# A change to a kernel

A Trainium2 kernel in Tile for eight cores. Each change is traced through the code before it is run; then its result is given, and at the end why.

## The inputs

From the reference program:

~~~python
D_MODEL = 1024
BATCH = 1
SEQ = 512
DEPTH = 2
D_MIX = D_MODEL
RET_HEADS = 8
RET_DK = 64
RET_DV = 64
RET_CHUNK = 128
ROPE_BASE = 10000.0
NSA_HEADS = 8
NSA_KV_HEADS = 2
NSA_GROUP = NSA_HEADS // NSA_KV_HEADS
NSA_DH = 64
CMP_BLOCK = 32
CMP_STRIDE = 16
CMP_HIDDEN = 4 * NSA_DH
SLC_BLOCK = 64
SLC_TOPN = 16
WINDOW = 512
Q_BLOCK = 128
D_FF = 2816
CONV_WIDTH = 3
RMS_EPS = 1e-6
SEL_FORCE = 1e3
NEG_INF = -1e30
IN_SPLITS = (RET_HEADS * RET_DK, RET_HEADS * RET_DK, RET_HEADS * RET_DV, RET_HEADS * RET_DV, NSA_HEADS * NSA_DH, 6 * NSA_KV_HEADS * NSA_DH, 3 * NSA_HEADS)
IN_COLS = 2 * RET_HEADS * RET_DK + 2 * RET_HEADS * RET_DV + NSA_HEADS * NSA_DH + 6 * NSA_KV_HEADS * NSA_DH + 3 * NSA_HEADS
kernel_name = 'hybrid_retnet_nsa_convffn_sandwich'
_drawn_inputs = setup_float32
def setup_float32(seed: int = 0) -> dict:
    key = jax.random.key(0)
    ks = jax.random.split(key, 24)
    nrm = lambda k, shape, s: jax.random.normal(k, shape, jnp.float32) * s
    gain = lambda k: 1.0 + 0.05 * jax.random.normal(k, (DEPTH, D_MODEL), jnp.float32)
    L = CMP_BLOCK * NSA_DH
    return {
        'x': nrm(ks[0], (BATCH, SEQ, D_MODEL), 1.0),
        'ln_mix_pre': gain(ks[1]),
        'ln_mix_post': gain(ks[2]),
        'ln_ffn_pre': gain(ks[3]),
        'ln_ffn_post': gain(ks[4]),
        'w_in': nrm(ks[5], (DEPTH, D_MODEL, IN_COLS), D_MODEL ** -0.5),
        'w_out': nrm(ks[6], (DEPTH, D_MIX, D_MODEL), D_MIX ** -0.5),
        'cmp_k_pos': nrm(ks[7], (DEPTH, CMP_BLOCK, NSA_DH), 0.1),
        'cmp_k_w1': nrm(ks[8], (DEPTH, L, CMP_HIDDEN), L ** -0.5),
        'cmp_k_b1': nrm(ks[9], (DEPTH, CMP_HIDDEN), 0.01),
        'cmp_k_w2': nrm(ks[10], (DEPTH, CMP_HIDDEN, NSA_DH), CMP_HIDDEN ** -0.5),
        'cmp_k_b2': nrm(ks[11], (DEPTH, NSA_DH), 0.01),
        'cmp_v_pos': nrm(ks[12], (DEPTH, CMP_BLOCK, NSA_DH), 0.1),
        'cmp_v_w1': nrm(ks[13], (DEPTH, L, CMP_HIDDEN), L ** -0.5),
        'cmp_v_b1': nrm(ks[14], (DEPTH, CMP_HIDDEN), 0.01),
        'cmp_v_w2': nrm(ks[15], (DEPTH, CMP_HIDDEN, NSA_DH), CMP_HIDDEN ** -0.5),
        'cmp_v_b2': nrm(ks[16], (DEPTH, NSA_DH), 0.01),
        'ffn_w_up': nrm(ks[17], (DEPTH, D_MODEL, 2 * D_FF), D_MODEL ** -0.5),
        'ffn_conv_w': nrm(ks[18], (DEPTH, CONV_WIDTH, 2 * D_FF), CONV_WIDTH ** -0.5),
        'ffn_conv_b': nrm(ks[19], (DEPTH, 2 * D_FF), 0.01),
        'ffn_w_down': nrm(ks[20], (DEPTH, D_FF, D_MODEL), D_FF ** -0.5),
    }
def setup_float32(seed=0):
    import zlib
    import numpy as np
    out = dict(_drawn_inputs(seed))
    spreads = {}
    factors = {'cmp_k_pos': 6.716,
     'cmp_k_b1': 64.0,
     'cmp_k_b2': 64.0,
     'cmp_v_b1': 8.0,
     'cmp_v_b2': 4.471,
     'ffn_conv_b': 4.197}
    for name, (base, spread) in spreads.items():
        noise = np.random.default_rng([zlib.crc32(name.encode()), seed]).standard_normal(out[name].shape)
        drawn = base * np.exp(spread * noise) if base else spread * noise
        out[name] = jnp.asarray(drawn.astype(out[name].dtype))
    for name, factor in factors.items():
        out[name] = (out[name] * factor).astype(out[name].dtype)
    return out
def setup_inputs():
    return {k: jnp.asarray(v).astype(jnp.bfloat16) for k, v in setup_float32(0).items()}
~~~

## The kernel

This version passes the check below. Parts that the changes do not touch are left out, as marked.

~~~python
import ml_dtypes
import numpy as np
import concourse.bass as bass
from concourse import mybir
BF = mybir.dt.bfloat16
F32 = mybir.dt.float32
ACT = mybir.ActivationFunctionType
ALU = mybir.AluOpType
AX = mybir.AxisListType
D = 1024
T = 512
EPS = 1e-6
NEG = -1e30
LNEXP = "natural_log_exp_and_others"
GELU = "gelu_apprx_tanh_and_others"
# ... lines 16 to 35 stand in the diff
    return {"x": (None, ("core_a", "core_b", "hbm"), None)}
def host_tables():
    half = 32
    inv = 1.0 / (10000.0 ** np.linspace(0.0, 1.0, half))
    ang = inv[:, None] * np.arange(T)[None, :]
    c64 = np.concatenate([np.cos(ang), np.cos(ang)], 0)
    s64 = np.concatenate([-np.sin(ang), np.sin(ang)], 0)
    lg = np.log(1.0 - 2.0 ** (-5.0 - np.arange(8)))[:, None, None]
    up, down = np.exp(lg * np.arange(T)), 0.125 * np.exp(-lg * np.arange(T))
    rope = np.stack([np.concatenate([a * up, a * down], 1) for a in (c64[None], s64[None])], 2)
    ident = np.eye(128)
    perm = np.zeros((128, 128))
    for m in range(128):
        base, d = (m // 64) * 64, m % 64
        perm[base + (d + 32) % 64, m] = 1.0
    p = np.arange(128)
    cmask = np.where(p[None, :] > p[:, None], NEG, 0.0)
    c = np.arange(31)
    t = np.arange(4)[None, :, None] * 128 + p[:, None, None]
    kmask = np.where(c[None, None, :] * 16 + 31 <= t, 0.0, NEG).reshape(128, 124)
    kmask_t = np.zeros((128, T))
    kmask_t[0:31] = np.where(c[:, None] * 16 + 31 <= np.arange(T)[None, :], 0.0, NEG)
    ones = np.ones((128, 128))
# ... lines 59 to 65 stand in the diff
    nc = tc.nc
    G = [list(range(8))]
    first_h, rope_h, small_h = host_tables()
    first_d = nc.inline_tensor(first_h, name="first_tab")
    rope_d = nc.inline_tensor(rope_h, name="rope_tab")
    small_d = nc.inline_tensor(small_h, name="small_tab")
    SYNC = mybir.DependencyInfo(mybir.DependencyClass.Sync, mybir.DependencyReason.DATA)
    with (
        tc.sbuf_pool(name="cst", bufs=1) as cst,
# ... lines 75 to 77 left out
        tc.psum_pool(name="ps", bufs=6) as ps,
        tc.psum_pool(name="pa", bufs=1) as pacc,
    ):
        gate = [None]
        def ld(out, in_, eng=None):
            i = (eng or nc.sync).dma_start(out=out, in_=in_)
            if gate[0] is not None:
                tc.add_manual_dep(i.ins, gate[0].ins.name, SYNC, reason="load gate")
            return i
        def big(name="big"):
            return ps.tile([128, T], F32, tag="big", name=name)
        def mm(out, lhsT, rhs, start, stop, **kw):
            return nc.tensor.matmul(out, lhsT=lhsT, rhs=rhs, start=start, stop=stop, **kw)
        xt = act.tile([64, D], BF, name="xt")
        ld(out=xt[:], in_=ins["x"][0, :, :])
        first = cst.tile([128, 256], BF, name="first")
        nc.scalar.dma_start(out=first[:], in_=first_d[:, :])
        ident, ones = first[:, 0:128], first[:, 128:256]
        stag0 = cst.tile([16, 128], BF, name="stag0")
        ld(out=stag0[:], in_=ins["ln_mix_pre"][:, :].rearrange("l (f p) -> (l f) p", p=128))
        pid = nc.sync.partition_id()
        h64 = pid * 64
        g64 = (pid // 4) * 64
        staga = cst.tile([64, 128], BF, name="staga")
        stagp = cst.tile([64, 128], BF, name="stagp")
        stagc = cst.tile([8, 2, 352], BF, name="stagc")
        b2row = cst.tile([1, 2, 64], BF, name="b2row")
# ... lines 105 to 117 stand in the diff
                ld(out=stagc[0:6, av, :], in_=ins["ffn_conv_w"][:, :, bass.ds(c0, 352)].rearrange("l j c -> (l j) c"))
                ld(out=stagc[6:8, av, :], in_=ins["ffn_conv_b"][:, bass.ds(c0, 352)])
        def load_win(l, part):
            if part == 0:
                win[l] = wts.tile([128, 8, 708], BF, name=f"win{l}")
            w = win[l]
            src = ins["w_in"][l].rearrange("(k p) n -> p k n", p=128)
            def sec(dst, col, n=64):
                ld(out=w[:, :, dst : dst + n], in_=src[:, :, bass.ds(col, n)])
# ... lines 127 to 141 left out
        def load_w1(l, part):
            if part == 0:
                w1s[l] = wts.tile([128, 32, 256], BF, tag="w1", name="w1"), wts.tile([128, 2, 2, 64], BF, tag=f"w2{l}", name=f"w2{l}")
            w1, w2 = w1s[l]
            for q in (2 * part, 2 * part + 1):
                for a, nm in enumerate(["k", "v"]):
                    src = ins[f"cmp_{nm}_w1"][l].rearrange("(s d) h -> d s h", d=64)
                    ld(out=w1[64 * a : 64 * a + 64, 8 * q : 8 * q + 8, :], in_=src[:, 8 * q : 8 * q + 8, :])
            if part:
                for a, nm in enumerate(["k", "v"]):
                    ld(out=w2[:, a, :, :], in_=ins[f"cmp_{nm}_w2"][l].rearrange("(c p) d -> p c d", p=128))
        def load_wo(l):
            w = wts.tile([128, 8, D], BF, tag="wo", name=f"wo{l}")
            for q in range(4):
                for a in range(2):
                    src = ins["w_out"][l, 512 * a : 512 * a + 512, :].rearrange("(r p) n -> p r n", p=64)
                    ld(out=w[64 * a : 64 * a + 64, 2 * q : 2 * q + 2, :], in_=src[:, 2 * q : 2 * q + 2, :])
            return w
        def load_wu(l):
            w = wts.tile([128, 8, 704], BF, tag="wu", name="wu")
            src = ins["ffn_w_up"][l].rearrange("(k p) n -> p k n", p=128)
            for kh in range(2):
                for av in range(2):
                    ld(out=w[:, 4 * kh : 4 * kh + 4, 352 * av : 352 * av + 352], in_=src[:, 4 * kh : 4 * kh + 4, bass.ds(pid * 352 + 2816 * av, 352)])
            return w
        def load_wd(l):
            w = wts.tile([128, 3, D], BF, tag="wd", name="wd")
            src = ins["ffn_w_down"][l]
            for i in range(3):
                ld(out=w[0 : MI[i], i, :], in_=src[bass.ds(pid * 352 + 128 * i, MI[i]), :])
# ... lines 172 to 174 left out
        eps = cst.tile([128, 1], F32, name="eps")
        nc.vector.memset(eps[:], EPS)
        one = cst.tile([128, 1], F32, name="one")
        nc.vector.memset(one[:], 1.0)
        def table(set_name, after=None):
            if after is None:
                return nc.scalar.preload_act_table_set(set_name)
            with tc.issue_after(after.ins):
# ... lines 183 to 185 left out
        xps = ps.tile([128, 8, 64], BF, tag="big", name="xps")
        for f in range(8):
            nc.tensor.transpose(xps[:, f, :], xt[:, 128 * f : 128 * f + 128], ident[0:64, 0:64])
        nc.vector.tensor_copy(x[:], xps[:])
        p0 = ps.tile([128, 16], BF, tag="big", name="pr0_ps")
# ... lines 191 to 193 left out
        pr = cst.tile([128, 128], F32, name="pr")
# ... lines 195 to 209 left out
        def square_x():
            sqs = []
            for a in range(2):
                sq = rot.tile([128, 4, 64], BF, tag=f"sq{a}", bufs=1, name="sq")
                nc.scalar.activation(sq[:], x[:, 4 * a : 4 * a + 4, :], ACT.Square)
                sqs.append(sq)
            return sqs
        def square_sum(sqs):
            ss = ps.tile([128, 64], F32, tag="big", name="ss")
            for f in range(8):
                last = mm(ss[:], ones, sqs[f // 4][:, f % 4, :], f == 0, f == 7)
            return ss, last
        def square_copy(ss):
            sxx = rot.tile([128, 3, 64], F32, tag="sxx", bufs=1, name="sxx")
            nc.vector.tensor_copy(sxx[:, 2, :], ss[:])
            return sxx
        def sum_squares():
            ss, last = square_sum(square_x())
            return ss, square_copy(ss), last
        def scaled_x(l, j):
            xg = rot.tile([128, 8, 64], F32, tag="xg", bufs=1, name="xg")
            for a in range(2):
                nc.gpsimd.tensor_tensor(xg[:, 4 * a : 4 * a + 4, :], x[:, 4 * a : 4 * a + 4, :], gain(l, j, a), op=ALU.mult)
            return xg
        def warm(after, n=15, rhs=None):
# ... lines 235 to 240 left out
        def gather(pre, rs):
            hT = [rot.tile([128, 4, 64], BF, tag=f"hT{a}", name=f"hT{a}") for a in range(2)]
            ev = [rot.tile([128, 8, 2, 64], BF, tag=f"ev{a}", name=f"ev{a}") for a in range(4)]
            with tc.collective(replica_groups=G, shared_outs=[e[:] for e in ev], sems=4) as cc:
                for a in range(2):
                    hi = nc.vector.tensor_tensor(hT[a][:], pre[:, 4 * a : 4 * a + 4, :], bc4(rs), op=ALU.mult)
# ... lines 247 to 254 left out
                for q in range(4):
                    cc.wait_inc(cc.sems[q], 16, acquire=[ev[q][:]])
            return ev, hi
        def mid_norm(l, j, ln, jn, parts, xg, sxx, split):
            mg = rot.tile([128, 8, 64], BF, tag="mg", bufs=1, name="mg")
            mgg = rot.tile([128, 8, 64], BF, tag="mgg", bufs=1, name="mgg")
            sm = ps.tile([128, 64], F32, tag="big", name="sm")
            sx = ps.tile([128, 2, 64], F32, tag="big", name="sx")
# ... lines 263 to 278 left out
            def weigh(a):
                f0, nf = split[a]
                nc.vector.scalar_tensor_tensor(p1[a][:, 0:nf, 0, :], mg[:, fsl(a), :], 2.0, x[:, fsl(a), :], op0=ALU.mult, op1=ALU.mult)
                nc.gpsimd.tensor_tensor(mgg[:, fsl(a), :], mg[:, fsl(a), :], gain_of(ln, jn, *split[a]), op=ALU.mult)
# ... lines 283 to 289 left out
            with tc.manual_schedule(engines={nc.vector.engine, nc.scalar.engine, nc.gpsimd.engine}):
# ... lines 291 to 311 left out
                nc.vector.tensor_tensor(p1[2][:, 0 : split[2][1], 1, :], mg[:, fsl(2), :], mg[:, fsl(2), :], op=ALU.mult)
                last = sums(2)
                lnv = root(rs1[:, 0, :], sm[:])
                with tc.issue_after(tab.ins):
                    nc.scalar.activation(rs1[:, 1, :], lnv[:], ACT.Exp, scale=-1.0)
                warm(last)
                def hp_mul(eng, f0, nf):
                    fs = slice(f0, f0 + nf)
                    eng.tensor_tensor(hp[:, fs, :], mgg[:, fs, :], rs1[:, 0, :].unsqueeze(1).to_broadcast([128, nf, 64]), op=ALU.mult)
                def hp_add(eng, f0, nf):
                    fs = slice(f0, f0 + nf)
                    eng.tensor_tensor(hp[:, fs, :], hp[:, fs, :], xg[:, fs, :], op=ALU.add)
                hp_mul(nc.gpsimd, 4, 4)
                hp_add(nc.gpsimd, 4, 4)
                nc.vector.tensor_tensor(sxx[:, 0:2, :], sx[:], rs1[:], op=ALU.mult)
                hp_mul(nc.vector, 0, 2)
                nc.vector.tensor_reduce(t[:], sxx[:].rearrange("p a t -> p t a"), axis=AX.X, op=ALU.add)
# ... lines 329 to 332 left out
                ev, hi = gather(hp, rs2)
                for a in range(2):
                    fs = slice(4 * a, 4 * a + 4)
                    nc.vector.tensor_tensor(mg[:, fs, :], mg[:, fs, :], rs1[:, 0, :].unsqueeze(1).to_broadcast([128, 4, 64]), op=ALU.mult)
                    nc.vector.tensor_tensor(x[:, fs, :], x[:, fs, :], mg[:, fs, :], op=ALU.add)
            return ev, hi
        PARTS = ((0, 4), (4, 3), (7, 1))
        DPARTS = ((0, 4), (4, 2), (6, 2))
        def acc_parts(nm, split):
            pools = ((pacc, "pa0"), (pacc, "pa1"), (ps, "big"))
            return [pool.tile([128, nf, 64], F32, tag=tg, name=f"{nm}{a}") for a, ((f0, nf), (pool, tg)) in enumerate(zip(split, pools))]
        xg = scaled_x(0, 0)
        ss, sxx, last = sum_squares()
        warm(last, 12, first[:, 0:256])
        rs = rot.tile([128, 64], BF, tag="rs", name="rs")
        root(rs[:], ss[:])
        ev, hi = gather(xg, rs)
        for l in range(2):
            gate[0] = hi
# ... lines 352 to 359 stand in the diff
                load_win(0, 2)
                rope = cst.tile([128, 2, T], BF, name="rope")
                ld(out=rope[:], in_=rope_d[bass.ds(pid * 128, 128), :].rearrange("p (a t) -> p a t", a=2))
                load_w1(0, 0)
                load_w1(0, 1)
                wo[l] = load_wo(l)
                load_conv()
            W = win[l]
            W1, W2 = w1s[l]
            g1 = None
            def hk(k):
                return ev[k // 2][:, :, k % 2, :]
            t3, t2, t4 = big("t3"), big("t2"), big("t4")
# ... lines 373 to 390 stand in the diff
                gate[0] = g1
                wo[l] = load_wo(l)
                wu[l] = load_wu(l)
                wd[l] = load_wd(l)
            nq = act.tile([128, T], BF, tag="nq", name="nq")
            ksw = act.tile([128, T], BF, tag="ksw", name="ksw")
            blk = act.tile([128, 32, 31], BF, tag="blk", name="blk")
            V = {}
# ... lines 399 to 409 left out
            sdo = act.tile([128, T], BF, tag="sdo", name="sdo")
            sdp = act.tile([128, 256], BF, tag="sdp", name="sdp")
            silu = act.tile([128, 4, 64], BF, tag="silu", name="silu")
            qr = act.tile([64, T], BF, tag="qr", name="qr")
            kr = act.tile([64, T], BF, tag="kr", name="kr")
            qk = act.tile([128, T], BF, tag="qk", name="qk")
            pct = act.tile([32, T], BF, tag="pct", name="pct")
# ... lines 417 to 420 left out
            y = act.tile([128, T], BF, tag="y", name="y")
            ub = act.tile([128, 258], F32, tag="ub", name="ub")
            nms, sds, pTs, obs = {}, {}, {}, {}
# ... lines 424 to 427 left out
            def x_xg():
                V["xg"] = scaled_x(l, 2)
            def x_sq():
                V["sq"] = square_x()
            def x_mm():
# ... lines 433 to 439 stand in the diff
                        blk[:, 16 * s1 : 16 * s1 + 16, :],
                        t3[:].rearrange("p (c s) -> p s c", s=16)[:, :, s1 : s1 + 31],
                        pr[:, c0 : c0 + 16].unsqueeze(2).to_broadcast([128, 16, 31]),
                        op=ALU.add,
                    )
            def tm_mm(m):
                tm = V["tm", m] = big("tm")
                for k in range(8):
                    for j in range(2):
                        mm(tm[64 * j : 64 * j + 64, 0:259], ev[k // 2][:, 2 * m + j, k % 2, :], W[:, k, 448:707], k == 0, k == 7)
            def tm_evac(m):
                tm = V["tm", m]
                nc.scalar.copy(vsw[:, m, :, 0:64], tm[:, 0:128].rearrange("p (b d) -> p b d", b=2))
                nc.scalar.copy(vt[:, m, 0:131], tm[:, 128:259])
            def rm_mm(m):
                n = 128 * (m + 1)
                qsl = slice(128 * m, 128 * m + 128)
                sp = V["sp", m] = [big("s0"), big("s1")]
# ... lines 458 to 465 stand in the diff
                    nm = nms[m, b] = rot.tile([128, 1], BF, tag=f"nm{b}", bufs=4, name="nm")
                    nc.vector.tensor_reduce(nm[:], V["sp", m][b][:, 0:n], axis=AX.X, op=ALU.max, negate=True)
            def rope_mm():
                V["sw"] = big("sw")
                mm(V["sw"][:], perm, qk[:], True, True)
            def rope_qc():
                V["qc"] = act.tile([128, T], BF, tag="qc", name="qc")
                nc.gpsimd.tensor_tensor(V["qc"][:], qk[:], rope[:, 0, :], op=ALU.mult)
            def rope_qs():
                V["qs"] = act.tile([128, T], BF, tag="qs", name="qs")
                nc.vector.tensor_tensor(V["qs"][:], V["sw"][:], rope[:, 1, :], op=ALU.mult)
            def rope_q():
                nc.vector.tensor_tensor(qr[:], V["qc"][0:64, :], V["qs"][0:64, :], op=ALU.add)
            def rope_k():
                nc.vector.tensor_tensor(kr[:], V["qc"][64:128, :], V["qs"][64:128, :], op=ALU.add)
            def cmp_mm():
                ck, cv = V["ck"], V["cv"] = big("ck"), big("cv")
# ... lines 483 to 486 left out
            def gelu_in():
                for a, src in enumerate([V["ck"], V["cv"]]):
                    c0 = 4 * a + 2 * l
                    nc.vector.tensor_tensor(
                        hf[:, a, :, :], src[:, 0:64].rearrange("p (h c) -> p h c", c=32)[:, :, 0:31],
                        pr[:, c0 : c0 + 2].unsqueeze(2).to_broadcast([128, 2, 31]), op=ALU.add,
                    )
                nc.vector.tensor_tensor(hu[:], hf[:], hf[:], op=ALU.mult)
                nc.vector.tensor_scalar(hu[:], hu[:], 0.044715, 1.0, op0=ALU.mult, op1=ALU.add)
                nc.vector.tensor_tensor(hu[:], hu[:], hf[:], op=ALU.mult)
            def gelu_sig():
                nc.scalar.activation(hu[:], hu[:], ACT.Exp, scale=-2.0 * float(np.sqrt(2.0 / np.pi)))
                nc.scalar.activation(hu[:], hu[:], ACT.Ln, bias=one[:])
                nc.scalar.activation(hu[:], hu[:], ACT.Exp, scale=-1.0)
            def gelu_out():
                nc.vector.tensor_tensor(hkv[:], hu[:], hf[:], op=ALU.mult)
            def kv_mm():
                kcp, vcp = V["kcp"], V["vcp"] = big("kcp"), big("vcp")
                for hc in range(2):
                    mm(kcp[0:64, 0:31], W2[:, 0, hc, :], hkv[:, 0, hc, 0:31], hc == 0, hc == 1)
                mm(vcp[0:31, 0:64], ones[0:1, 0:31], b2row[0:1, l, :], True, False)
                for hc in range(2):
                    mm(vcp[0:31, 0:64], hkv[:, 1, hc, 0:31], W2[:, 1, hc, :], False, hc == 1)
            def kv_evac():
                nc.vector.tensor_scalar(kcT[:, 0:31], V["kcp"][0:64, 0:31], pr[0:64, 8 + l : 9 + l], None, op0=ALU.add)
                nc.vector.tensor_copy(vc[0:31, 0:64], V["vcp"][0:31, 0:64])
            def sc_mm():
                scp = V["scp"] = big("scp")
                mm(scp[:, 0:124], ident, kmask, True, False)
                for m in range(4):
                    mm(scp[:, 31 * m : 31 * m + 31], nq[0:64, 128 * m : 128 * m + 128], kcT[:, 0:31], False, m == 3)
            def sct_mm():
                sct = V["sct"] = big("sct")
                mm(sct[0:31, :], kcT[:, 0:31], nq[0:64, :], True, False)
                mm(sct[0:31, :], ident[0:31, 0:31], kmask_t, False, False)
            def sc_max():
                mx = rot.tile([128, 4], F32, tag="mx", name="mx")
                nc.vector.tensor_reduce(mx[:], V["scp"][:, 0:124].rearrange("p (m c) -> p m c", c=31), axis=AX.X, op=ALU.max)
                nc.vector.tensor_scalar(nmc[:], mx[:], -5e29, -1.0, op0=ALU.max, op1=ALU.mult)
            def sc_sub():
                for m in range(4):
                    mm(V["sct"][0:31, 128 * m : 128 * m + 128], nmc[:, m : m + 1].to_broadcast([128, 31]), ident, False, m == 3)
            def sc_exp():
                nc.scalar.activation(pct[0:31, :], V["sct"][0:31, :], ACT.Exp)
            def oc_mm():
                oc = V["oc"] = big("oc")[:, 0:260].rearrange("p (m d) -> p m d", d=65)
                for m in range(4):
                    mm(oc[:, m, :], pct[0:31, 128 * m : 128 * m + 128], vc[0:31, :], True, True)
            def oc_div():
                rc = rot.tile([128, 4], F32, tag="rcc", name="rcc")
                nc.vector.scalar_tensor_tensor(rc[:], V["oc"][:, :, 64], 1e-30, eg1[:, :, 0], op0=ALU.max, op1=ALU.mult)
                nc.vector.reciprocal(rc[:], rc[:])
                nc.vector.tensor_tensor(obc[:], V["oc"][:, :, 0:64], rc[:].unsqueeze(2).to_broadcast([128, 4, 64]), op=ALU.mult)
            def gate_eg():
                nc.scalar.activation(eg[:], vt[:, :, 64:131], ACT.Exp, scale=-1.0)
            def gate_e1():
                nc.gpsimd.tensor_scalar(eg1[:], eg[:, :, 64:67], 1.0, None, op0=ALU.add)
            def gate_sg():
                nc.scalar.activation(sg[:], eg[:, :, 0:64], ACT.Ln, bias=one[:])
                nc.scalar.activation(sg[:], sg[:], ACT.Exp, scale=-1.0)
            def gate_silu():
                nc.gpsimd.tensor_tensor(silu[:], sg[:], vt[:, :, 64:128], op=ALU.mult)
            def rd_mm():
                st = V["rd"] = big("rd")
                for kb in range(4):
                    c = slice(128 * kb, 128 * kb + 128)
                    mm(st[:, c], kr[:, c], qr[:, c], True, True)
            def ro1_mm():
                st = V["ro1"] = big("ro1")
                mm(st[:, 0:384], kr[:, 0:128], qr[:, 128:T], True, True)
                mm(st[:, 384:T], kr[:, 256:384], qr[:, 384:T], True, True)
            def ro2_mm():
                st = V["ro2"] = big("ro2")
                mm(st[:, 0:256], kr[:, 128:256], qr[:, 256:T], True, True)
            def rd_mul():
                nc.vector.tensor_tensor(
                    sdd[:], V["rd"][:].rearrange("p (k q) -> p k q", q=128), tri.unsqueeze(1).to_broadcast([128, 4, 128]), op=ALU.mult
                )
            def ro1_cp():
                nc.scalar.copy(sdo[:], V["ro1"][:])
            def ro2_cp():
# ... lines 568 to 573 left out
            def ro_mm():
# ... lines 575 to 578 left out
            def ro_sq():
                nc.scalar.activation(rsq[:], V["ro"][:], ACT.Square)
            def ro_gate():
                nc.vector.tensor_tensor(og[:], V["ro"][:], silu[:], op=ALU.mult)
            def ro_red():
                V["rss"] = rot.tile([128, 4], F32, tag="rss", name="rss")
                nc.vector.tensor_reduce(V["rss"][:], rsq[:], axis=AX.X, op=ALU.add)
            def ro_rs():
# ... lines 587 to 589 left out
            def ro_norm():
                nc.gpsimd.tensor_tensor(og[:], og[:], V["rss"][:].unsqueeze(2).to_broadcast([128, 4, 64]), op=ALU.mult)
            def pr_mm(m):
                n = 128 * (m + 1)
                qsl = slice(128 * m, 128 * m + 128)
                st = V["st", m] = [big("st0"), big("st1")]
                for kb in range(m + 1):
                    for b in range(2):
                        rb = slice(64 * b, 64 * b + 64)
                        mm(st[b][:, 128 * kb : 128 * kb + 128], ksw[rb, 128 * kb : 128 * kb + 128], nq[rb, qsl], kb == 0, False)
                for b in range(2):
                    mm(st[b][:, 128 * m : n], ident, cmask_t, False, False)
                    mm(
                        st[b][:, 0:n].rearrange("p (k q) -> p k q", q=128),
                        nms[m, b][:, 0:1].to_broadcast([128, 128]),
                        ident.unsqueeze(1).to_broadcast([128, m + 1, 128]),
                        False, True,
                    )
            def pr_exp(m):
                n = 128 * (m + 1)
                pTs[m] = [rot.tile([128, T], BF, tag=f"p{b}", bufs=4, name="p") for b in range(2)]
                for b in range(2):
                    nc.scalar.activation(pTs[m][b][:, 0:n], V["st", m][b][:, 0:n], ACT.Exp)
            def v_mm(m):
                oa = V["oa", m] = pacc.tile([128, 2, 65], F32, tag=f"pa{m % 2}", name="oa")
                for b in range(2):
                    for kb in range(m + 1):
                        mm(oa[:, b, :], pTs[m][b][:, 128 * kb : 128 * kb + 128], vsw[:, kb, b, :], kb == 0, kb == m)
            def v_div(m):
                oa = V["oa", m]
                rc = rot.tile([128, 2], F32, tag="rc", name="rc")
                nc.vector.scalar_tensor_tensor(rc[:], oa[:, :, 64], 1e-30, eg1[:, m, 1:3], op0=ALU.max, op1=ALU.mult)
                nc.vector.reciprocal(rc[:], rc[:])
                ob = obs[m] = rot.tile([128, 2, 64], BF, tag="ob", bufs=4, name="ob")
                nc.vector.tensor_tensor(ob[:], oa[:, :, 0:64], rc[:].unsqueeze(2).to_broadcast([128, 2, 64]), op=ALU.mult)
            def y_mm(half):
                ms = (2 * half, 2 * half + 1)
                yp = big("yp")
                for k, m in enumerate(ms):
                    c = slice(128 * k, 128 * k + 128)
                    mm(yp[0:64, c], og[:, m, :], ident, True, True)
                    mm(yp[64:128, c], obc[:, m, :], ident, True, False)
                    for b in range(2):
                        last = mm(yp[64:128, c], obs[m][:, b, :], ident, False, b == 1)
                V["y", half], V["last"] = yp, last
            def t1_mm():
                fm(t1, 320, range(8))
            def qk_cp():
                nc.scalar.copy(qk[:], t1[:])
            def y_cp(half):
                if half:
                    nc.scalar.copy(y[:, 256:512], V["y", 1][:, 0:256])
                else:
# ... lines 643 to 655 stand in the diff
                    gate_eg, gate_e1, gate_sg, gate_silu, rd_mm, ro1_mm, ro2_mm, rd_mul, ro1_cp, ro2_cp, ro_mm, ro_sq, ro_gate,
                    ro_red, ro_rs, ro_norm, pr_mm, pr_exp, v_mm, v_div, y_mm, y_cp, t1_mm, qk_cp,
                )}
                for name in ORDER[l].split():
# ... lines 660 to 666 stand in the diff
            with tc.collective(replica_groups=G, shared_outs=[yall[:]], sems=1) as cc:
                cc.remote_dma_broadcast_einops(
                    yall[:], y[:].rearrange("p (s t) -> p s t", s=8), remote_sem=cc.sems[0], rearrange="R p S t -> S p R t"
                )
                cc.wait_inc(cc.sems[0], 16, acquire=[yall[:]])
            mix = acc_parts("mix", PARTS)
            for a, (f0, nf) in enumerate(PARTS):
                for f in range(nf):
                    for r in range(8):
                        g0 = mm(mix[a][:, f, :], wo[l][:, r, 128 * (f0 + f) : 128 * (f0 + f) + 128], yall[:, r, :], r == 0, r == 7)
                        if a == 0 and f == 0 and r == 0:
                            gate[0] = g0
            if l == 0:
                wu[0] = load_wu(0)
            ev, hi = mid_norm(l, 1, l, 2, mix, xg, sxx, PARTS)
            U = wu[l]
            if l == 1:
                gb = cst.tile([128, 2, 256], BF, name="gb")
                for h in range(2):
                    nc.scalar.dma_start(
                        out=gb[64 * h : 64 * h + 64, :, :].rearrange("p a c -> p (a c)"),
                        in_=ins["ln_ffn_post"][1:2, 512 * h : 512 * h + 512].to_broadcast([64, 512]),
                    )
            gt = [rot.tile([MI[i], T], BF, tag=f"g{i}", bufs=1, name="g") for i in range(3)]
            ga = [rot.tile([128, T], BF, tag=f"ga{i % 2}", bufs=1, name="ga") for i in range(3)]
# ... lines 692 to 695 left out
            def cw(st, j):
                c = 8 * st + 3 * l + j
                return prc[:, c : c + 1]
            def cb_(st):
                return prc[:, 8 * st + 6 + l : 8 * st + 7 + l]
            def up(p, col, ks):
                for k in ks:
                    g0 = mm(p[:], U[:, k, col : col + 128], ev[k // 2][:, :, k % 2, :], k == 0, k == 7)
                return g0
            def up_half(p, ks):
                for k in ks:
                    for h, col in enumerate([608, 256]):
                        mm(p[64 * h : 64 * h + 64, :], U[:, k, col : col + 64], ev[k // 2][:, :, k % 2, :], k == 0, k == 7)
            def up_small(p, ks):
                for k in ks:
                    for h, col in enumerate([672, 320]):
                        for b in range(2):
                            r = 64 * h + 32 * b
                            mm(p[r : r + 32, 0:256], U[:, k, col : col + 32], ev[k // 2][:, 4 * b : 4 * b + 4, k % 2, :], k == 0, k == 7, tile_position=(0, r))
            def conv_act(p, st):
                ca = rot.tile([128, T], F32, tag=f"ca{st % 2}", name="ca")
                nc.scalar.activation(ca[:], p[:], ACT.Identity, bias=cb_(st), scale=cw(st, 2))
                return ca
            def conv_dve(p, st, ca):
                cb = rot.tile([128, T], BF, tag=f"cb{st % 2}", name="cb")
                nc.vector.scalar_tensor_tensor(ca[:, 1:T], p[:, 0 : T - 1], cw(st, 1), ca[:, 1:T], op0=ALU.mult, op1=ALU.add)
                nc.vector.scalar_tensor_tensor(cb[:, 2:T], p[:, 0 : T - 2], cw(st, 0), ca[:, 2:T], op0=ALU.mult, op1=ALU.add)
# ... lines 723 to 726 left out
            def prologue():
                if l == 0:
                    pt = big("prc_ps")
                    for st, (h, av, c, n) in enumerate(((0, 0, 0, 128), (0, 1, 0, 128), (0, 0, 128, 128), (0, 1, 128, 128), (0, 1, 256, 64), (0, 1, 320, 32))):
                        mm(pt[0:n, 8 * st : 8 * st + 8], stagc[:, av, c : c + n], ident[0:8, 0:8], True, True)
                    mm(pt[64:128, 32:40], stagc[:, 0, 256:320], ident[0:8, 0:8], True, True)
                    for r, av in ((32, 1), (64, 0), (96, 0)):
                        mm(pt[r : r + 32, 40:48], stagc[:, av, 320:352], ident[0:8, 0:8], True, True, tile_position=(0, r))
# ... lines 735 to 741 stand in the diff
                return None, None
            def x_tok():
                xps = big("xtok_ps")
                for f in range(4):
                    for a, part in enumerate([xh, xl]):
                        for h in range(2):
                            mm(xps[64 * h : 64 * h + 64, 128 * f : 128 * f + 128], part[:, 4 * h + f, :], ident, f == 0 and a == 0, f == 3 and a == 1)
                nc.scalar.copy(xtok[:].rearrange("p a c -> p (a c)"), xps[:])
# ... lines 750 to 760 left out
            def down(f, i):
                if i == 0:
                    dps[f] = pacc.tile([128, T], F32, tag=f"pa{f}", name="dp") if f < 2 else big("dp")
                    if f == 7:
                        dps[8] = big("dq")
                mi = MI[i]
                q, u = f // 2, f % 2
                for half in range(2):
                    dt = dps[7 + half] if f == 7 else dps[f]
                    st, sp = i == 0 and (half == 0 or f == 7), i == 2 and (half == 1 or f == 7)
                    if l == 0:
                        if f < 7 and half:
                            continue
                        c = slice(256 * half, 256 * half + 256) if f == 7 else slice(0, T)
                        mm(dt[:, c], wd[l][0:mi, i, 128 * f : 128 * f + 128], gs[i][:, c], i == 0, i == 2)
                        continue
                    for s4 in (2 * half, 2 * half + 1):
                        c = 64 * (4 * u + s4)
                        for h in range(2):
                            mm(
# ... lines 781 to 783 left out
                                st and s4 % 2 == 0, sp and s4 % 2 == 1,
                            )
            def send(f, cc):
# ... lines 787 to 793 left out
                if f == 7:
                    h = 4 if l == 0 else 256
                    sl = (lambda t, c: t[:, c, :]) if l == 0 else (lambda t, c: t[:, c])
                    nc.vector.tensor_copy(sl(dst, slice(0, h)), sl(src, slice(0, h)))
                    nc.scalar.copy(sl(dst, slice(h, 2 * h)), sl(src2, slice(h, 2 * h)))
# ... lines 799 to 812 left out
            ):
                prologue()
                a0, a1, sm_ = big("a0"), big("a1"), big("sm")
                for ks in ([0, 1], [2, 3], [4, 5, 6, 7]):
                    g0 = up(a0, 0, ks)
                    if l == 0 and ks[0] == 0:
                        gate[0] = g0
# ... lines 820 to 822 left out
                        load_win(1, 2)
                        load_w1(1, 0)
                    up(a1, 352, ks)
                    if ks[0] != 2:
                        up_small(sm_, ks if ks[0] == 0 else range(2, 8))
# ... lines 828 to 834 stand in the diff
                cv0 = conv_dve(a0, 0, ca0)
                cv1 = conv_dve(a1, 1, ca1)
                nc.scalar.copy(ub[:, 2:258], sm_[:, 0:256])
                for h in range(2):
                    nc.scalar.copy(ub[64 * h + 32 : 64 * h + 64, 0:2], sm_[64 * h : 64 * h + 32, 254:256])
                nc.scalar.activation(cas[:], sm_[:, 0:256], ACT.Identity, bias=cb_(5), scale=cw(5, 2))
                nc.scalar.activation(ub1[:], ub[:, 1:257], ACT.Copy, scale=cw(5, 1))
                nc.scalar.activation(ub0[:], ub[:, 0:256], ACT.Copy, scale=cw(5, 0))
                b0, b1 = big("b0"), big("b1")
                up(b0, 128, range(8))
                gelu(ga[0][:], cv0[:])
                nc.gpsimd.tensor_tensor(cas[:], cas[:], ub1[:], op=ALU.add)
# ... lines 847 to 854 stand in the diff
                up_half(c0, range(8))
                gelu(gas[:], cbs[64:128, :])
                ca1 = conv_act(b1, 3)
                for b in range(2):
                    r = slice(32 * b, 32 * b + 32)
                    nc.gpsimd.tensor_tensor(gt[2][64:96, 256 * b : 256 * b + 256], gas[r, :], cbs[r, :], op=ALU.mult)
                gelu(ga[1][:], cv0[:])
                cv1 = conv_dve(b1, 3, ca1)
                nc.vector.tensor_tensor(gt[1][:], ga[1][:], cv1[:], op=ALU.mult)
# ... lines 864 to 867 left out
                nc.vector.tensor_tensor(gt[2][0:64, :], ga[2][0:64, :], cv0[0:64, :], op=ALU.mult)
# ... lines 869 to 872 left out
                    down(f, 0)
                    down(f, 1)
                for f in range(8):
                    if f == 7:
                        down(f, 0)
# ... lines 878 to 883 stand in the diff
                dn = acc_parts("dn", DPARTS)
                for q, (f, n) in enumerate(piece):
                    a = 0 if f < 4 else 1 if f < 6 else 2
                    f0, nf = DPARTS[a]
                    for r in range(8):
                        mm(dn[a][:, f - f0 : f - f0 + n, :], ident, drcv[q][:, r, :, :], r == 0 and f == f0, r == 7 and f + n == f0 + nf)
                ev, hi = mid_norm(0, 3, 1, 0, dn, xg, sxx, DPARTS)
        dn = [
            pool.tile([128, 128 * n], F32, tag=tg, name=f"dnt{a}")
            for a, (n, pool, tg) in enumerate([(2, pacc, "pa0"), (1, pacc, "pa1"), (1, ps, "big")])
        ]
        cols = [slice(0, 256), slice(256, 384), slice(384, 512)]
# ... lines 896 to 903 left out
        with tc.manual_schedule(engines={nc.tensor.engine, nc.vector.engine, nc.scalar.engine}):
            ss = ps.tile([128, 1], F32, tag="big", name="ssf")
            scratch = big("scratch")
            for a in range(3):
                for q in ([0, 1], [2], [3])[a]:
                    for r in range(8):
                        c = 128 * (q % 2) if a == 0 else 0
                        mm(dn[a][:, c : c + 128], ident, drcv[q][:, r, :, :].rearrange("p f t -> p (f t)"), r == 0 and c == 0, r == 7 and q != 0)
                if a == 1:
                    for _ in range(3):
                        mm(scratch[:], ident, small[:, 0:T], True, True)
                nc.scalar.activation(junk[:, cols[a]], dn[a][:], ACT.Square, accum_out=ssp[:, a : a + 1])
                nc.vector.tensor_tensor(md[:, cols[a]], dn[a][:], gbf[:, cols[a]], op=ALU.mult)
            for a in range(3):
                mm(ss[:], foldf[:], ssp[:, a : a + 1], a == 0, a == 2)
            with tc.issue_after(tab.ins):
                nc.scalar.activation(rs[:], ss[:], ACT.Ln, bias=eps[:], scale=1.0 / D)
                nc.scalar.activation(rs[:], rs[:], ACT.Exp, scale=-0.5)
            with tc.collective(replica_groups=G, shared_outs=[o[:] for o in oall], sems=4) as cc:
                for b in range(4):
                    c = slice(128 * b, 128 * b + 128)
                    nc.vector.scalar_tensor_tensor(oo[b][:], md[:, c], rs[:], xtf[:, c], op0=ALU.mult, op1=ALU.add)
# ... lines 926 to 935 left out
~~~

## The check

Each version is built for the chip and then run in the instruction-level simulator with its race detector on. The run must end, and the outputs must be finite and agree with the reference within bounds. A version can fail by a data race, a semaphore race, a deadlock, NaN or inf, wrong values, a read of memory that it has not written, or a refusal by the build. The simulator fills memory that was never written with NaN and refuses most reads of bytes that still belong to an earlier tile. Tile gives a tile its slot at its first write; tiles of one tag take their slots in the order in which the code first writes them, while other ready work may be reordered; a deadlock over slots is found when the kernel is built. The race detector takes semaphore waits and drains, with what follows from them, as order. Queue order serves between TensorE's matmuls and transposes, except in the row-tile case below; on another engine it does not order a compute instruction's write after an earlier compute instruction's read, whatever the distance. It also counts as data races, when nothing orders them, two engines on one PSUM bank and 32-partition quadrant, reads included; two matmuls from different row tiles of one tiling mode into one bank and quadrant; and two Pool instructions in which different Q7 cores both read or both write the same 16 partitions, the cores being counted from each operand's start partition. A wait on an engine's compute instruction covers its earlier compute instructions. Most reads of SBUF or PSUM bytes last written under another tensor's name are refused, padding included.

## Change 1, to the kernel above

~~~diff
--- before.py
+++ after.py
@@ -16,20 +16,20 @@
 MI = [128, 128, 96]
 ORDER = [
     """
-    rm_mm:3 x_xg blk_add t1_mm rm_red:3 rm_mm:1 qk_cp tm_mm:1 rm_red:1 rope_qc rope_mm tm_mm:2 rope_qs
-    rope_k pr_mm:3 rope_q tm_evac:2 tm_evac:1 tm_mm:3 pr_exp:3 ro1_mm tm_evac:3 rd_mm ro2_mm tm_mm:0
-    rd_mul ro2_cp ro1_cp cmp_mm tm_evac:0 gate_eg gate_sg v_mm:3 gelu_in rm_mm:2 gate_silu rm_mm:0 ro_mm
-    gate_e1 rm_red:2 gelu_sig pr_mm:1 rm_red:0 pr_mm:2 ro_sq gelu_out pr_exp:1 ro_gate kv_mm ro_red
-    pr_exp:2 kv_evac v_div:3 ro_rs sc_mm sct_mm sc_max ro_norm v_mm:1 sc_sub v_div:1 v_mm:2 sc_exp
-    pr_mm:0 v_div:2 pr_exp:0 oc_mm v_mm:0 oc_div v_div:0 y_mm:1 y_mm:0 y_cp:1 y_cp:0
+    t1_mm blk_add tm_mm:3 qk_cp rope_qc rope_mm tm_evac:3 tm_mm:2 rope_qs x_xg rope_q tm_mm:0 rope_k
+    tm_evac:2 ro1_mm tm_evac:0 ro2_mm rm_mm:2 ro1_cp tm_mm:1 rm_red:2 ro2_cp rm_mm:1 tm_evac:1 rm_mm:3
+    rm_red:1 rd_mm gate_eg rm_red:3 gate_sg gate_e1 cmp_mm gate_silu rd_mul ro_mm gelu_in rm_mm:0 pr_mm:3
+    ro_gate gelu_sig pr_mm:1 rm_red:0 pr_exp:3 gelu_out kv_mm pr_exp:1 v_mm:3 kv_evac pr_mm:0 ro_sq
+    v_div:3 sc_mm pr_exp:0 sct_mm sc_max ro_red v_mm:0 v_mm:1 sc_sub v_div:0 ro_rs pr_mm:2 v_div:1 sc_exp
+    ro_norm pr_exp:2 oc_mm oc_div v_mm:2 v_div:2 y_mm:0 y_mm:1 y_cp:0 y_cp:1
     """,
     """
-    x_xg rm_mm:3 x_sq blk_add t1_mm rm_red:3 cmp_mm qk_cp rope_qc tm_mm:1 gelu_in rope_mm tm_evac:1
-    tm_mm:0 rope_qs gelu_sig rope_k tm_mm:2 rope_q tm_evac:0 gelu_out rd_mm tm_evac:2 kv_mm rd_mul ro2_mm
-    tm_mm:3 ro2_cp kv_evac rm_mm:1 tm_evac:3 rm_mm:2 rm_red:1 ro1_mm gate_eg sc_mm rm_red:2 gate_sg
-    gate_e1 pr_mm:3 ro1_cp sc_max gate_silu sct_mm pr_exp:3 rm_mm:0 ro_mm rm_red:0 sc_sub ro_sq ro_gate
-    pr_mm:2 sc_exp ro_red oc_mm pr_exp:2 v_mm:3 oc_div pr_mm:1 v_mm:2 v_div:3 pr_exp:1 ro_rs v_div:2
-    v_mm:1 pr_mm:0 v_div:1 x_mm ro_norm pr_exp:0 x_cp v_mm:0 y_mm:1 v_div:0 y_cp:1 y_mm:0 y_cp:0
+    t1_mm blk_add x_sq tm_mm:1 qk_cp rope_qc rm_mm:1 tm_evac:1 cmp_mm rm_red:1 rope_mm gelu_in rm_mm:3
+    tm_mm:3 rope_qs gelu_sig tm_mm:0 rope_q rm_red:3 tm_evac:3 tm_mm:2 tm_evac:0 gelu_out rope_k kv_mm
+    tm_evac:2 ro2_mm ro1_mm kv_evac ro2_cp rm_mm:2 ro1_cp sc_mm rm_red:2 gate_eg pr_mm:3 gate_sg gate_e1
+    sc_max rd_mm sct_mm pr_exp:3 rd_mul gate_silu sc_sub rm_mm:0 sc_exp pr_mm:2 rm_red:0 oc_mm pr_exp:2
+    ro_mm oc_div pr_mm:0 v_mm:3 ro_sq ro_gate pr_mm:1 pr_exp:0 ro_red v_mm:0 v_div:3 pr_exp:1 ro_rs
+    v_div:0 v_mm:1 v_div:1 ro_norm v_mm:2 v_div:2 x_xg y_mm:0 y_mm:1 y_cp:0 y_cp:1
     """,
 ]
 def input_shard_spec():
@@ -59,7 +59,8 @@
     first = np.concatenate([ident, ones], 1)
     fold = np.tile(np.eye(64), (2, 2))
     tri = np.where(p[None, :] >= p[:, None], 1.0, 0.0)
-    small = np.concatenate([perm, cmask, cmask.T, kmask_t, kmask, fold, tri], 1)
+    halves = [np.tile(t[64 * a : 64 * a + 64], (2, 1)) for t in (ident, cmask) for a in range(2)]
+    small = np.concatenate([perm, cmask, cmask.T, kmask_t, kmask, fold, tri] + halves, 1)
     bf = ml_dtypes.bfloat16
     return first.astype(bf), rope.reshape(8 * 128, 2 * T).astype(bf), small.astype(bf)
 def kernel(tc, ins, outs):
@@ -105,13 +106,13 @@
         nc.gpsimd.memset(staga[:], 0.0)
         def load_small():
             for a, nm in enumerate(["cmp_k_pos", "cmp_v_pos"]):
-                ld(stagp[:, 64 * a : 64 * a + 64], ins[nm][:, :, :].rearrange("l s d -> (l s) d"), nc.scalar)
+                ld(stagp[:, 64 * a : 64 * a + 64], ins[nm][:, :, :].rearrange("l s d -> (l s) d"), nc.gpsimd)
             for a, nm in enumerate(["cmp_k_b1", "cmp_v_b1"]):
-                ld(staga[4 * a : 4 * a + 4, :], ins[nm][:, :].rearrange("l (f p) -> (l f) p", p=128), nc.scalar)
-            ld(staga[8:10, 0:64], ins["cmp_k_b2"][:, :], nc.scalar)
-            ld(b2row[0:1, :, :], ins["cmp_v_b2"][:, :].unsqueeze(0), nc.scalar)
+                ld(staga[4 * a : 4 * a + 4, :], ins[nm][:, :].rearrange("l (f p) -> (l f) p", p=128), nc.gpsimd)
+            ld(staga[8:10, 0:64], ins["cmp_k_b2"][:, :], nc.gpsimd)
+            ld(b2row[0:1, :, :], ins["cmp_v_b2"][:, :].unsqueeze(0), nc.gpsimd)
             for j, nm in enumerate(["ln_mix_post", "ln_ffn_pre", "ln_ffn_post"]):
-                ld(staga[16 + 16 * j : 32 + 16 * j, :], ins[nm][:, :].rearrange("l (f p) -> (l f) p", p=128), nc.scalar)
+                ld(staga[16 + 16 * j : 32 + 16 * j, :], ins[nm][:, :].rearrange("l (f p) -> (l f) p", p=128), nc.gpsimd)
         def load_conv():
             for av in range(2):
                 c0 = pid * 352 + av * 2816
@@ -352,8 +353,9 @@
             if l == 0:
                 load_win(0, 1)
                 load_small()
-                small = cst.tile([128, 4 * 128 + T + 252], BF, name="small")
+                small = cst.tile([128, 8 * 128 + T + 252], BF, name="small")
                 ld(out=small[:], in_=small_d[:, :])
+                halves = small[:, 764 + T : 1276 + T].rearrange("p (j c) -> p j c", c=128)
                 fold, tri = small[:, 508 + T : 636 + T], small[:, 636 + T : 764 + T]
                 perm, cmask, cmask_t = small[:, 0:128], small[:, 128:256], small[:, 256:384]
                 kmask_t, kmask = small[0:31, 384 : 384 + T], small[:, 384 + T : 508 + T]
@@ -373,18 +375,18 @@
             def fm(ps_t, cols, ks):
                 for k in ks:
                     mm(ps_t[:], W[:, k, cols : cols + 128], hk(k), k == 0, k == 7)
-            def fm_dup(ps_t, cols, ks):
+            def fm_split(ps_t, cols, ks):
                 nonlocal g1
                 for k in ks:
-                    first_mm = g1 is None
-                    g1 = mm(ps_t[0:64, :], W[:, k, cols : cols + 64], hk(k), k == 0, k == 7)
-                    mm(ps_t[64:128, :], W[:, k, cols : cols + 64], hk(k), k == 0, k == 7)
-                    if l == 1 and first_mm:
-                        gate[0] = g1
-                        load_w1(1, 1)
+                    for b in range(2):
+                        first_mm = g1 is None
+                        g1 = mm(ps_t[64 * b : 64 * b + 64, 0:256], W[:, k, cols : cols + 64], ev[k // 2][:, 4 * b : 4 * b + 4, k % 2, :], k == 0, k == 7)
+                        if l == 1 and first_mm:
+                            gate[0] = g1
+                            load_w1(1, 1)
             t1 = big("t1")
             for ks in ([0, 1], [2, 3], [4, 5, 6, 7]):
-                fm_dup(t2, 128, ks)
+                fm_split(t2, 128, ks)
                 fm(t4, 192, ks)
                 fm(t3, 0, ks)
             if l == 1:
@@ -433,7 +435,14 @@
                 V["ss"] = square_sum(V["sq"])[0]
             def x_cp():
                 V["sxx"] = square_copy(V["ss"])
+            def pra():
+                pt = ps.tile([128, 128], BF, tag="big", name="pra_ps")
+                nc.tensor.transpose(pt[:, 0:64], staga[:, :], ident[0:64, 0:64])
+                nc.tensor.transpose(pt[:, 64:128], stagp[:, :], ident[0:64, 0:64])
+                nc.vector.tensor_copy(pr[:], pt[:])
             def blk_add():
+                if l == 0:
+                    pra()
                 for s1 in range(2):
                     c0 = 64 + 32 * l + 16 * s1
                     nc.vector.tensor_tensor(
@@ -458,8 +467,10 @@
                 for b in range(2):
                     rb = slice(64 * b, 64 * b + 64)
                     mm(sp[b][:, 0:n], nq[rb, qsl], ksw[rb, 0:n], True, False)
-                for b in range(2):
-                    mm(sp[b][:, qsl], ident, cmask, False, True)
+                for a in range(2):
+                    for b in range(2):
+                        r = slice(64 * b, 64 * b + 64)
+                        mm(sp[b][:, qsl], halves[r, a, :], halves[r, 2 + a, :], False, a == 1)
             def rm_red(m):
                 n = 128 * (m + 1)
                 for b in range(2):
@@ -643,13 +654,12 @@
                     nc.vector.tensor_copy(y[:, 0:256], V["y", 0][:, 0:256])
             with tc.manual_schedule(engines={nc.tensor.engine, nc.vector.engine, nc.scalar.engine, nc.gpsimd.engine}):
                 early()
-                nc.scalar.mul(nq[:], t2[:], 0.125)
+                for b in range(2):
+                    lo, hi_ = slice(64 * b, 64 * b + 64), slice(64 - 64 * b, 128 - 64 * b)
+                    c = slice(256 * b, 256 * b + 256)
+                    nc.scalar.mul(nq[lo, c], t2[lo, 0:256], 0.125)
+                    nc.vector.tensor_scalar(nq[hi_, c], t2[lo, 0:256], 0.125, None, op0=ALU.mult)
                 nc.scalar.copy(ksw[:], t4[:])
-                if l == 0:
-                    pt = ps.tile([128, 128], BF, tag="big", name="pra_ps")
-                    nc.tensor.transpose(pt[:, 0:64], staga[:, :], ident[0:64, 0:64])
-                    nc.tensor.transpose(pt[:, 64:128], stagp[:, :], ident[0:64, 0:64])
-                    nc.vector.tensor_copy(pr[:], pt[:])
                 table_ = {f.__name__: f for f in (
                     x_xg, x_sq, x_mm, x_cp, blk_add, tm_mm, tm_evac, rm_mm, rm_red, rope_mm, rope_qc, rope_qs, rope_q, rope_k,
                     cmp_mm, gelu_in, gelu_sig, gelu_out, kv_mm, kv_evac, sc_mm, sct_mm, sc_max, sc_sub, sc_exp, oc_mm, oc_div,
@@ -660,7 +670,11 @@
                     fn, _, arg = name.partition(":")
                     table_[fn](*([int(arg)] if arg else []))
                     if name == "y_mm:0":
+                        if l == 1:
+                            x_mm()
                         warm(V["last"], 3)
+                if l == 1:
+                    x_cp()
             xg = V["xg"]
             sxx = V.get("sxx", sxx)
             yall = rot.tile([128, 8, 64], BF, tag="yall", bufs=1, name="yall")
@@ -735,7 +749,7 @@
                     nc.vector.tensor_copy(prc[:], pt[:, 0:48])
             def x_side():
                 if l == 0:
-                    return scaled_x(1, 0), sum_squares()[1]
+                    return scaled_x(1, 0), square_x()
                 nc.gpsimd.tensor_copy(xh[:], x[:])
                 nc.gpsimd.tensor_tensor(xl[:], x[:], xh[:], op=ALU.subtract)
                 nc.gpsimd.tensor_copy(foldf[:], fold)
@@ -828,7 +842,7 @@
                     if ks[0] == 0:
                         xs = x_side()
                         if l == 0:
-                            xg, sxx = xs
+                            xg, sqs = xs
                         early_gelu = rot.tile([128, 1], F32, tag="eg1", name="early_gelu")
                         nc.scalar.activation(early_gelu[:], one[:], ACT.Gelu_apprx_tanh)
                 ca0, ca1 = conv_act(a0, 0), conv_act(a1, 1)
@@ -847,8 +861,6 @@
                 nc.gpsimd.tensor_tensor(cbs[:], cas[:], ub0[:], op=ALU.add)
                 nc.vector.tensor_tensor(gt[0][:], ga[0][:], cv1[:], op=ALU.mult)
                 up(b1, 480, range(8))
-                if l == 1:
-                    x_tok()
                 ca0 = conv_act(b0, 2)
                 cv0 = conv_dve(b0, 2, ca0)
                 c0 = big("c0")
@@ -878,6 +890,10 @@
                         down(f, 1)
                     down(f, 2)
                     send(f, cc)
+                if l == 0:
+                    sxx = square_copy(square_sum(sqs)[0])
+                else:
+                    x_tok()
                 for q in range(np_):
                     cc.wait_inc(cc.sems[q], 16, acquire=[drcv[q][:]])
             if l == 0:
~~~

### Trace

1. The diff, hunk by hunk.
 - `ORDER`: both lists reordered. `x_mm` and `x_cp` leave list 1. Touches tags `big` (6 slots), `pa0`, `pa1`.
 - `host_tables`: `small` gains four 128-column blocks.
 - `load_small`: queue changes from `nc.scalar` to `nc.gpsimd` for `stagp`, `staga`, `b2row`.
 - `small` grows from 1276 to 1788 columns (1 KiB per partition); `halves` view.
 - `fm_split` replaces `fm_dup`: `t2` holds two 256-column halves.
 - `pra()` holds the transposes into `pr`, called from `blk_add` at l=0.
 - `rm_mm`: mask added by K=64 matmuls.
 - `nq`: four evacuations on two engines.
 - `x_mm` after `y_mm:0`, `x_cp` after the list, at l=1.
 - `x_side` returns `square_x()`; `square_sum` and `square_copy` follow the last `send`.
 - `x_tok` moves to the same place at l=1.

2. Table widths. The old columns are 128·3 + 512 + 124 + 128 + 128 = 1276, and 764+T is 1276. The new blocks add 512, giving 1788; the tile has 1024+512+252 = 1788. `halves` covers `764 + T : 1276 + T`, or 1276 to 1788, as 4×128. Block 0 is identity rows 0–63 in both partition halves, block 1 rows 64–127; blocks 2 and 3 are the same rows of `cmask`. Width and order close.

3. Does `rm_mm` still add the mask? With r either half, a=0 adds the product of identity rows 0–63 with `cmask` rows 0–63; a=1 adds rows 64–127. The sum is `cmask`. Stop falls on a=1; the opening matmul `mm(sp[b][:, 0:n], nq[rb, qsl], ksw[rb, 0:n], True, False)` has start. Do different row tiles meet in one bank? `sp[0]` now receives only operands at partitions 0–63 and `sp[1]` only 64–127, and they are separate `big` tiles, so separate banks. Both operands of each matmul start at the same partition. `halves` is set at l=0 in function scope and serves l=1.

4. `fm_split`. For b=0 the output is `t2[0:64, 0:256]` and the moving operand is `ev[k // 2][:, 0:4, k % 2, :]`, 4×64 = 256 tokens, 0–255. For b=1 it is `t2[64:128, 0:256]` with blocks 4–7, tokens 256–511. Can the b=1 start clear b=0's bits? The PSUM page of the Trainium skill limits the clearing to the quadrants written: 0–1 against 2–3. So each accumulates k=0..7 alone. These are column tiles with a full 128-row contraction, not row tiles. `first_mm` is true only at k=0, b=0 of the first call, so `load_w1(1, 1)` runs once.

5. `nq`. b=0: lo 0:64, hi_ 64:128, columns 0:256. b=1: lo 64:128, hi_ 0:64, columns 256:512. Scalar writes (0:64, 0:256) and (64:128, 256:512); Vector writes (64:128, 0:256) and (0:64, 256:512). All 128×512 cells are written once. Columns 256:512 of `t2` are unwritten, and no printed line reads them. Could Scalar and Vector collide on bank `t2`, as both read the same quadrants? Tile serialises two engines in one bank within a tensor, reads included, so the pair gets a semaphore. The Vector operand is a legal PSUM read with an immediate scalar and an SBUF output.

6. `load_small` on Pool. No cast, no transpose, no `pid` register in any of these accesses, so no register of the sync engine is needed on Pool. `nc.gpsimd.memset(staga[:], 0.0)` precedes the loads and Tile puts a wait on the overlap. The gate is the Vector `hi`, already issued in `gather`; it does not depend on these loads. No cycle.

7. `pra`. Who reads `pr` before it is written at l=0? List 0 opens `t1_mm blk_add`; `t1_mm` reads `W` and `ev`. `pra()` runs before the `blk_add` arithmetic, and `x_xg`, `gelu_in`, `kv_evac` all come later. `early()` already ran ahead of the old `pra` block. `stagp` and `staga` are whole through loads plus the memset. Closed.

8. Slots of `big`, list 0, live after each item. Start: `t3` (`t2`, `t4` read). `t1_mm` 2; `pra` 3 then 2; `blk_add` 1; `tm_mm:3` 2; `qk_cp` 1; `rope_mm` 2; after `tm_mm:0` 2; `ro2_mm` 2; `rm_mm:2` 4; `ro1_cp` 3; `tm_mm:1` 4; `rm_red:2` 2; `ro2_cp` 1; `rm_mm:1` 3; `tm_evac:1` 2; `rm_mm:3` 4; `rm_red:1` 2; `rd_mm` 3; `rm_red:3` 1; `cmp_mm` 3; `rd_mul` 2; `ro_mm` 3 (its pool is left out; taken as `big`); `gelu_in` 1; `rm_mm:0` 3; `pr_mm:3` 5; `pr_mm:1` 7.

9. Seven against six, if `ro` is in `big`: is that a deadlock? The tiles are `ro`, two of `rm_mm:0`, two of `pr_mm:3`, two of `pr_mm:1`. The last, `st1`, needs a slot. On Vector the next items are `ro_gate` and `rm_red:0`; `ro_gate` needs `ro_mm` and `gate_silu`, and `rm_red:0` needs only `rm_mm:0`. On Scalar `gelu_sig` then `pr_exp:3` need `gelu_in` and `pr_mm:3`. None of them needs `pr_mm:1`. The schedule fixes each engine's own order, so `rm_red:0` frees a slot while Tensor waits. `rm_red:0` allocates no `big` tile, so first-write order is not upset. No cycle.

10. The rest of list 0: `rm_red:0` 5, `pr_exp:3` 3, `kv_mm` 5, `pr_exp:1` 3, `kv_evac` 1, `pr_mm:0` 3, `ro_sq` 2, `sc_mm` 3, `pr_exp:0` 1, `sct_mm` 2, `sc_max` 1, `pr_mm:2` 3, then falling; `y` tiles plus `warm` about 3. `pa1`: `v_mm:3`, `v_div:3`, `v_mm:1`, `v_div:1`; `pa0`: 0 then 2 with `v_div:0` between.

11. List 1: peak is 4, for example `cmp_mm` with `s0`, `s1`, `ck`, `cv`; `tm_mm:0` with two scores, `tm3`, `tm0`; `pr_mm:2` with `ro`-free state `sct` consumed. `pa1` sees `v_mm:3`, `v_div:3`, `v_mm:1`; `pa0` sees 0, `v_div:0`, 2. At the end `y_mm:0`, `ss`, `warm`, `y_mm:1` stay within six.

12. Producers before consumers. List 0: evacuations 3, 2, 0, 1 precede `gate_eg`; `rope_k` precedes `ro1_mm`; `rd_mul`, `ro1_cp`, `ro2_cp` precede `ro_mm`; `gate_silu` precedes `ro_gate`; each `rm_red:m` precedes `pr_mm:m`; `kv_evac` precedes `sc_mm`; `sc_max`, `sc_sub`, `sc_exp`, `oc_mm` are in order; `ro_norm`, `oc_div` and all `v_div` precede `y_mm`. List 1: `rope_q` and `rope_k` precede `ro2_mm`; `tm_evac:2` is last of the evacuations and precedes `gate_eg`; `gate_e1` precedes `oc_div`; `ro_mm` follows `rd_mul`; `rm_red:0` precedes `pr_mm:0`. Every name in both lists is in `table_`.

13. `x_mm`, `x_cp` at l=1: `x_sq` sets `V["sq"]` before `y_mm:0`; `x_cp` sets `V["sxx"]` before `V.get("sxx", sxx)`. Tags `sq0`, `sq1`, `sxx`, `xg` have one buffer each; their former tiles were read in `mid_norm(0, 3, ...)` or the l=0 sum. `x` is not changed between.

14. FFN end at l=0: `sqs` is set at `ks[0] == 0`, and no other `square_x` runs before `square_sum(sqs)`. `ss` takes a slot after all sends, whose readers do not wait on it. `sxx` is written before `mid_norm` uses it, after the earlier `mid_norm` finished with the old one. At l=1 `x_tok` reads `xh`, `xl` from `x_side`; its printed output `xtok` feeds the final stage. The lines using it are left out; nothing printed between the old and new place reads it.

15. Weighing. The riskiest new access is the point at `pr_mm:1`, seven tiles if `ro` is in `big`, closed by `rm_red:0` depending only on `rm_mm:0`. Next is the shared read of `t2`, closed by Tile's bank serialisation. No fault found in the printed lines; the forecast is a pass, with the left-out users of `xtok` and `warm` as residue.

Verdict before the run: it passes the check (chance of passing: 83 in 100).

### Result

The version passed the check.

## Why change 1 passed

A near version read memory that it had not written, or went out of bounds:

~~~text
concourse.bass_interp.WorkerFailure: Worker process crashed during simulation: 1 (exit code 1), 2 (exit code 1), 3 (exit code 1), 4 (exit code 1), 5 (exit code 1), 8 (exit code 1)
Worker 1 raised RuntimeError: Attempt to read data for sbuf tensor pr_151 (id: 18) accessed memory that's uninitialized
(The other workers' errors are in this exception's `raised`, and on stderr.)
~~~

From that version to this one (the hunks that bear on the fault; 4 others are left out):

~~~diff
--- before.py
+++ after.py
@@ -17,18 +17,18 @@
 ORDER = [
     """
-    rm_mm:3 x_xg blk_add t1_mm rm_red:3 rm_mm:1 qk_cp tm_mm:1 rm_red:1 rope_qc rope_mm tm_mm:2 rope_qs
-    rope_k pr_mm:3 rope_q tm_evac:2 tm_evac:1 tm_mm:3 pr_exp:3 ro1_mm tm_evac:3 rd_mm ro2_mm tm_mm:0
-    rd_mul ro2_cp ro1_cp cmp_mm tm_evac:0 gate_eg gate_sg v_mm:3 gelu_in rm_mm:2 gate_silu rm_mm:0 ro_mm
-    gate_e1 rm_red:2 gelu_sig pr_mm:1 rm_red:0 pr_mm:2 ro_sq gelu_out pr_exp:1 ro_gate kv_mm ro_red
-    pr_exp:2 kv_evac v_div:3 ro_rs sc_mm sct_mm sc_max ro_norm v_mm:1 sc_sub v_div:1 v_mm:2 sc_exp
-    pr_mm:0 v_div:2 pr_exp:0 oc_mm v_mm:0 oc_div v_div:0 y_mm:1 y_mm:0 y_cp:1 y_cp:0
+    t1_mm blk_add tm_mm:3 qk_cp rope_qc rope_mm tm_evac:3 tm_mm:2 rope_qs x_xg rope_q tm_mm:0 rope_k
+    tm_evac:2 ro1_mm tm_evac:0 ro2_mm rm_mm:2 ro1_cp tm_mm:1 rm_red:2 ro2_cp rm_mm:1 tm_evac:1 rm_mm:3
+    rm_red:1 rd_mm gate_eg rm_red:3 gate_sg gate_e1 cmp_mm gate_silu rd_mul ro_mm gelu_in rm_mm:0 pr_mm:3
+    ro_gate gelu_sig pr_mm:1 rm_red:0 pr_exp:3 gelu_out kv_mm pr_exp:1 v_mm:3 kv_evac pr_mm:0 ro_sq
+    v_div:3 sc_mm pr_exp:0 sct_mm sc_max ro_red v_mm:0 v_mm:1 sc_sub v_div:0 ro_rs pr_mm:2 v_div:1 sc_exp
+    ro_norm pr_exp:2 oc_mm oc_div v_mm:2 v_div:2 y_mm:0 y_mm:1 y_cp:0 y_cp:1
     """,
     """
-    x_xg rm_mm:3 x_sq blk_add t1_mm rm_red:3 cmp_mm qk_cp rope_qc tm_mm:1 gelu_in rope_mm tm_evac:1
-    tm_mm:0 rope_qs gelu_sig rope_k tm_mm:2 rope_q tm_evac:0 gelu_out rd_mm tm_evac:2 kv_mm rd_mul ro2_mm
-    tm_mm:3 ro2_cp kv_evac rm_mm:1 tm_evac:3 rm_mm:2 rm_red:1 ro1_mm gate_eg sc_mm rm_red:2 gate_sg
-    gate_e1 pr_mm:3 ro1_cp sc_max gate_silu sct_mm pr_exp:3 rm_mm:0 ro_mm rm_red:0 sc_sub ro_sq ro_gate
-    pr_mm:2 sc_exp ro_red oc_mm pr_exp:2 v_mm:3 oc_div pr_mm:1 v_mm:2 v_div:3 pr_exp:1 ro_rs v_div:2
-    v_mm:1 pr_mm:0 v_div:1 ro_norm pr_exp:0 v_mm:0 y_mm:1 v_div:0 y_cp:1 y_mm:0 y_cp:0
+    t1_mm blk_add x_sq tm_mm:1 qk_cp rope_qc rm_mm:1 tm_evac:1 cmp_mm rm_red:1 rope_mm gelu_in rm_mm:3
+    tm_mm:3 rope_qs gelu_sig tm_mm:0 rope_q rm_red:3 tm_evac:3 tm_mm:2 tm_evac:0 gelu_out rope_k kv_mm
+    tm_evac:2 ro2_mm ro1_mm kv_evac ro2_cp rm_mm:2 ro1_cp sc_mm rm_red:2 gate_eg pr_mm:3 gate_sg gate_e1
+    sc_max rd_mm sct_mm pr_exp:3 rd_mul gate_silu sc_sub rm_mm:0 sc_exp pr_mm:2 rm_red:0 oc_mm pr_exp:2
+    ro_mm oc_div pr_mm:0 v_mm:3 ro_sq ro_gate pr_mm:1 pr_exp:0 ro_red v_mm:0 v_div:3 pr_exp:1 ro_rs
+    v_div:0 v_mm:1 v_div:1 ro_norm v_mm:2 v_div:2 x_xg y_mm:0 y_mm:1 y_cp:0 y_cp:1
     """,
 ]
~~~

The place most easily broken is the first read of `pr`. Its writer, `nc.vector.tensor_copy(pr[:], pt[:])`, now sits in `pra()`, which runs only when `blk_add` is called at `l == 0`. In the kernel before the change that copy stood ahead of the loop over `ORDER[l].split()`, so any order of names was safe for `pr`. Now the list itself must put `blk_add` before every other reader of `pr`.

The near version's first list began `rm_mm:3 x_xg blk_add`. `rm_mm` uses only `nq`, `ksw` and mask operands. `x_xg` calls `scaled_x(l, 2)`, which multiplies by `gain(l, j, a)`. The body of `gain` is left out, but `x_xg` is the only candidate ahead of `blk_add`, and the `ln_ffn_pre` rows are loaded into `staga`, which `pra` transposes into `pr`. The message fits: `sbuf tensor pr_151` was read while uninitialized. Tile can order a read only after writes already traced, so it had no producer to wait for.

The passing list begins `t1_mm blk_add` and places `x_xg` after `rope_qs`; `gelu_in` and `kv_evac` come later too. List 1 runs after `pr` is filled. The deciding rule comes from the code's trace order and the message.

On a chip. No chip run of this version is shown, and a pass in the simulator leaves that open.

The trace in hindsight. The forecast was right. Step 7 decided it: `blk_add` calls `pra()` second in list 0, and `x_xg`, `gelu_in` and `kv_evac` follow. It did not derive that `x_xg` reads `pr`, since `gain` is left out, but it placed that call correctly. The slot counts of steps 8 to 11 were recounted: at `pr_mm:1` seven if `ro` is in `big`, then relieved by `rm_red:0`, and six if it is not; and a peak of 4 in list 1.

Step 8 guessed the pool of `ro`; step 14 rested on left-out uses of `xtok`. The pass settles, for the build and simulator, the slots at `pr_mm:1`, the `t2` halves read by two engines, and the late `x_tok`.

To carry over. When a table's fill moves into a function called from a schedule list, check in each list that this name comes before every reader of the table, including readers that reach it through a helper such as `gain`.
